# A change to a kernel

A Trainium2 kernel in Tile. Each change is traced through the code before it is run; then its result is given, and at the end why.

## The inputs

From the reference program:

~~~python
D_MODEL = 1024
BATCH = 1
SEQ = 1024
DEPTH = 1
MLSTM_HEADS = 4
MLSTM_WIDTH = D_MODEL
MLSTM_HEAD_DIM = MLSTM_WIDTH // MLSTM_HEADS
MLSTM_CHUNK = 128
CONV_WIDTH = 4
S5_WIDTH = D_MODEL // 2
S5_GROUP = 16
S5_GROUPS = S5_WIDTH // S5_GROUP
S5_STATE = 64
DT_MIN = 0.001
DT_MAX = 0.1
N_BRANCHES = 2
NORM_EPS = 1e-6
IN_TOTAL = 3 * MLSTM_WIDTH + 2 * MLSTM_HEADS + 2 * S5_WIDTH + N_BRANCHES * D_MODEL
kernel_name = "hybrid_mlstm_s5_gated_block"
_first_inputs = setup_inputs
_narrow_inputs = setup_inputs
~~~

The reference program's inputs, by name, type and shape:

~~~text
x: float32 [1, 1024, 1024]
norm_pre_g: float32 [1, 1024]
w_in: float32 [1, 1024, 6152]
conv_w: float32 [1, 4, 1024]
conv_b: float32 [1, 1024]
w_q: float32 [1, 4, 256, 256]
w_k: float32 [1, 4, 256, 256]
w_v: float32 [1, 4, 256, 256]
b_i: float32 [1, 4]
b_f: float32 [1, 4]
head_g: float32 [1, 1024]
skip_a: float32 [1, 1024]
w_a_out: float32 [1, 1024, 1024]
lam_re: float32 [1, 32, 64]
lam_im: float32 [1, 32, 64]
log_dt: float32 [1, 32]
B_re: float32 [1, 32, 64, 16]
B_im: float32 [1, 32, 64, 16]
C_re: float32 [1, 32, 16, 64]
C_im: float32 [1, 32, 16, 64]
D_skip: float32 [1, 32, 16]
w_glu: float32 [1, 512, 512]
b_glu: float32 [1, 512]
w_b_out: float32 [1, 512, 1024]
w_o: float32 [1, 1024, 1024]
norm_post_g: float32 [1, 1024]
~~~

## The kernel

This version passes the check below. Parts that the changes do not touch are left out, as marked.

~~~python
import math
from collections import deque
from contextlib import ExitStack
import concourse.bass as bass
import concourse.tile as tile
from concourse import mybir
from concourse._compat import with_exitstack
from concourse.masks import make_identity
F32 = mybir.dt.float32
F32R = mybir.dt.float32r
I32 = mybir.dt.int32
AF = mybir.ActivationFunctionType
ALU = mybir.AluOpType
PSUM = bass.MemoryType.PSUM
P = 128
L = 1024
D = 1024
KT = D // P
H = 4
DH = 256
NCH = 8
G = 32
GP = 16
NS = 64
NG = 16
TS = 8
DV = DH + 2
EPS = 1e-6
NEG = -1.0e30
OFF_U, OFF_Z, OFF_O, OFF_IF, OFF_UB, OFF_ZB, OFF_G = 0, 1024, 2048, 3072, 3080, 3592, 4104
@with_exitstack
def hybrid_block(ctx, tc, x, norm_pre_g, w_in, conv_w, conv_b, w_q, w_k, w_v, b_i, b_f, head_g,
# ... lines 33 to 36 left out
    V, A, PE, PL, SY = nc.vector, nc.scalar, nc.tensor, nc.gpsimd, nc.sync
    def sbpool(name, bufs=1):
        return tc.tile_pool(name=name, bufs=bufs, reuse_waits="tile")
    main = ctx.enter_context(sbpool("main"))
    wp = ctx.enter_context(sbpool("wp", 2))
    ps = ctx.enter_context(tc.tile_pool(name="ps", bufs=1, space=PSUM))
    def bank():
        return ps.tile([P, 512], F32, tag="pp", bufs=3, name="pp")
    def mbank():
        return ps.tile([P, 512], F32, tag="pm", bufs=5, name="pm")
    dscr = ctx.enter_context(tc.tile_pool(name="dscr", bufs=1, space=bass.MemoryType.DRAM))
    t1_d = dscr.tile([D, L], F32, name="t1_d")
    t2_d = dscr.tile([D, L], F32, name="t2_d")
    zb_d = dscr.tile([512, L], F32, name="zb_d")
    yg_d = dscr.tile([512, L], F32, name="yg_d")
    gb_d = dscr.tile([D, L], F32, name="gb_d")
    pa_d = dscr.tile([D, L], F32, name="pa_d")
    yh_d = dscr.tile([768, L], F32, name="yh_d")
    yl_d = dscr.tile([768, L], F32, name="yl_d")
    cs_d = dscr.tile([D, L], F32, name="cs_d")
    sz_d = dscr.tile([D, L], F32, name="sz_d")
    so_d = dscr.tile([L, D], F32, name="so_d")
    int_d = dscr.tile([32, P], F32, name="int_d")
    nm_d = dscr.tile([32, P], F32, name="nm_d")
    ident = main.tile([P, P], F32, name="ident")
    make_identity(nc, ident)
    halfm = main.tile([P, 8], F32, name="halfm")
    PL.memset(halfm, -0.5)
    pending = deque()
    def store(dst, src):
        pending.append(lambda: SY.dma_start(dst, src))
    stage2 = []
    early = []
    def defer(f, n=1):
        stage2.append([n, f])
    def step2():
        old = list(stage2)
        stage2.clear()
        for n, f in old:
            if n > 1:
                stage2.append([n - 1, f])
            else:
                f()
    def flush2():
        while stage2:
            step2()
    def tick():
        while pending:
            pending.popleft()()
    xh = [main.tile([P, L], F32R, tag=f"xh{k}", name=f"xh{k}") for k in range(KT)]
    xl = [main.tile([P, L], F32R, tag=f"xl{k}", name=f"xl{k}") for k in range(KT)]
    def dma_w(parts, kt, ncol):
        if ncol == 768:
            raws = []
            for c0, ps_ in ((0, parts[:2]), (512, parts[2:])):
                raw = wp.tile([P, kt, 256 * len(ps_)], F32, tag="wr", name="wr")
# ... lines 93 to 99 left out
        for k0 in range(0, kt, step):
            n = min(step, kt - k0)
            raw = wp.tile([P, n, ncol], F32, tag="wr", name="wr")
# ... lines 103 to 110 left out
    def split_w(kt, ncol, raws):
        wh = wp.tile([P, kt, ncol], F32R, tag="wh", name="wh")
        wl = wp.tile([P, kt, ncol], F32R, tag="wl", name="wl")
        for k0, n, raw, c0, w in raws:
            hi = wh[:, k0:k0 + n, c0:c0 + w]
            A.activation(hi, raw, AF.Copy)
            V.tensor_tensor(wl[:, k0:k0 + n, c0:c0 + w], raw, hi.bitcast(F32), op=ALU.subtract)
        return wh, wl
# ... lines 119 to 122 left out
    def plan(key, parts, kt, ncol):
        order.append((key, parts, kt, ncol))
    def fetch():
        if order and not raw_q:
            key, parts, kt, ncol = order.popleft()
            raw_q.append((key, kt, ncol, dma_w(parts, kt, ncol)))
    def pump():
        if not ready:
            fetch()
            if raw_q:
                key, kt, ncol, raws = raw_q.popleft()
                ready.append((key, split_w(kt, ncol, raws)))
        pending.append(fetch)
    def take(key, ahead=True):
        pump()
        k, w = ready.popleft()
        assert k == key, (k, key)
        if ahead:
            pump()
        return w
    def win_piece(off, n=256):
        return [w0[:, off:off + n]]
    def dot3(o, lh, ll, rh, rl, k, first, last):
        PE.matmul(o, lh, rh, start=first, stop=False)
        PE.matmul(o, lh, rl, start=False, stop=False)
        PE.matmul(o, ll, rh, start=False, stop=last)
    def proj_cm(o, w, mcol, rh, rl, sl, ks=None, first=True, last=True):
        wh, wl = w
        ks = list(range(len(rh))) if ks is None else ks
        for i, k in enumerate(ks):
            dot3(o, wh[:, i, mcol:mcol + P], wl[:, i, mcol:mcol + P], rh[k][:, sl], rl[k][:, sl], k,
                 first and i == 0, last and i == len(ks) - 1)
    def proj_tm(o, lhs_h, lhs_l, w, c0, n, nk):
        wh, wl = w
        for k in range(nk):
            dot3(o, lhs_h(k), lhs_l(k), wh[:, k, c0:c0 + n], wl[:, k, c0:c0 + n], k, k == 0,
                 k == nk - 1)
    HS = [slice(0, 512), slice(512, 1024)]
    fillers = deque()
    def run(u):
        tick()
        pre, body = u
        if pre:
            pre()
        if fillers and fillers[0][0]:
            fillers[0][0]()
            fillers[0] = (None,) + fillers[0][1:]
        while early:
            early.pop(0)()
        new = len(stage2)
        body()
        fresh = stage2[new:]
        del stage2[new:]
        step2()
        stage2.extend(fresh)
    def fill(n=1):
        for _ in range(n):
            if fillers:
                run(fillers.popleft())
    def unit(body, pre=None):
        return (pre, body)
    for i in range(1):
# ... lines 185 to 187 left out
    for i in range(1, 8):
        plan(("g", i), win_piece(OFF_G + 256 * i), KT, 256)
    for i in range(2):
        plan(("zb", i), win_piece(OFF_ZB + 256 * i), KT, 256)
    plan("glu", [w_glu[0]], 4, 512)
    for i in range(2):
        plan(("yb", i), [w_b_out[0][:, 512 * i:512 * i + 512]], 4, 512)
    for h in range(H):
        if h == 0:
            plan(("o", 0), [w0[:, OFF_O:OFF_O + 256], w0[:, OFF_IF:OFF_IF + 8]], KT, 264)
        else:
            plan(("o", h), win_piece(OFF_O + DH * h), KT, 256)
        plan(("u", h), win_piece(OFF_U + DH * h), KT, 256)
        plan(("z", h), win_piece(OFF_Z + DH * h), KT, 256)
        plan(("qkv", h), [w_q[0, h], w_k[0, h], w_v[0, h]], 2, 768)
    for i in range(4):
        plan(("ya", i), [w_a_out[0][0:768, 256 * i:256 * i + 256]], 6, 256)
    plan("ya3", [w_a_out[0][768:1024, :]], 2, 1024)
    for i in range(4):
        plan(("wo", i), [w_o[0][:, 256 * i:256 * i + 256]], KT, 256)
    pa = ExitStack()
    gp_ = pa.enter_context(sbpool("gp", 3))
    prep = ExitStack()
    xp = prep.enter_context(sbpool("xp", 8))
    ssx = xp.tile([P, NCH], F32, tag="ssx", bufs=1, name="ssx")
    def load_x(t):
        xt = xp.tile([P, D], F32, tag="xt", name="xt")
        SY.dma_start(xt, x[0, t * P:(t + 1) * P, :])
        return xt
    def norm_x(t, xt):
        s = ssx[:, t:t + 1]
        jk = xp.tile([P, D], F32, tag="junk", bufs=2, name="junk")
        A.activation(jk, xt, AF.Square, accum_out=s)
        PL.tensor_scalar(s, s, 1.0 / D, EPS, op0=ALU.mult, op1=ALU.add)
        PL.tensor_tensor(s, s, halfm[:, 0:1], op=ALU.pow)
        V.tensor_scalar(xt, xt, s, None, op0=ALU.mult)
    def evac_x(hf, k, pt):
        A.activation(xh[k][:, HS[hf]], pt, AF.Copy, scale=gpre[:, k:k + 1])
        V.scalar_tensor_tensor(xl[k][:, HS[hf]], pt, gpre[:, k:k + 1],
                               xh[k][:, HS[hf]].bitcast(F32), op0=ALU.mult, op1=ALU.subtract)
    def trans_x(hf, k, xts):
        pt = mbank()
        for t in range(4):
            PE.transpose(pt[:, t * P:(t + 1) * P], xts[t][:, k * P:(k + 1) * P], ident)
        evac_x(hf, k, pt)
    def spill_tanh(o, dst):
        t = gp_.tile([P, 512], F32, tag="tg", bufs=3, name="tg")
        A.activation(t, o, AF.Tanh, scale=0.5)
        store(dst, t)
    cur = {}
    def g_unit(i, m, hf):
        if m == 0 and hf == 0:
            cur["g"] = take(("g", i))
        o = bank()
        proj_cm(o, cur["g"], m * P, xh, xl, HS[hf])
        ct = 2 * i + m
        dst = (t1_d if ct < 8 else t2_d)[(ct % 8) * P:(ct % 8 + 1) * P, HS[hf]]
        spill_tanh(o, dst)
    def zb_unit(i, m, hf):
        if m == 0 and hf == 0:
            cur["zb"] = take(("zb", i))
        o = bank()
        proj_cm(o, cur["zb"], m * P, xh, xl, HS[hf])
        t = gp_.tile([P, 512], F32, tag="tg", bufs=3, name="tg")
        A.activation(t, o, AF.Tanh, scale=0.5)
        V.scalar_tensor_tensor(t, t, 1.0, o, op0=ALU.add, op1=ALU.mult)
        ct = 2 * i + m
        store(zb_d[ct * P:(ct + 1) * P, HS[hf]], t)
    xts = [load_x(t) for t in range(4)]
    NPAR = 68
    prow = xp.tile([NPAR, P], F32, tag="prow", bufs=1, name="prow")
    r0 = 0
    for src, n in ((norm_pre_g, 8), (conv_w, 32), (conv_b, 8), (head_g, 8), (skip_a, 8), (b_glu, 4)):
        src = src[0]
        src = src.rearrange("j (k p) -> (j k) p", p=P) if len(src.shape) == 2 else \
            src.rearrange("(k p) -> k p", p=P)
        SY.dma_start(prow[r0:r0 + n, :], src)
# ... lines 265 to 267 left out
    par = main.tile([P, NPAR], F32, name="par")
    gpre, cw, cb = par[:, 0:8], par[:, 8:40].rearrange("p (j k) -> p j k", j=4), par[:, 40:48]
    pts = [bank() if k < 3 else mbank() for k in range(KT)]
    for i in range(24):
        PE.transpose(pts[i % 4][:, :P], ident, ident)
    for t in range(4):
        norm_x(t, xts[t])
        for k in range(KT):
            PE.transpose(pts[k][:, t * P:(t + 1) * P], xts[t][:, k * P:(k + 1) * P], ident)
        if t == 2:
# ... lines 278 to 280 left out
    hg, sk, bgl = par[:, 48:56], par[:, 56:64], par[:, 64:68]
    for k in range(KT):
        evac_x(0, k, pts[k])
        if k == 1:
            pump()
    V.tensor_scalar(par[:, 48:64], par[:, 48:64], 0.25, None, op0=ALU.mult)
    V.tensor_scalar(bgl, bgl, 0.5, None, op0=ALU.mult)
    for t in range(4):
        norm_x(t + 4, xts2[t])
    run(unit(lambda: g_unit(0, 0, 0)))
    for k in range(4):
        trans_x(1, k, xts2)
    run(unit(lambda: g_unit(0, 1, 0)))
    for k in range(4, 8):
        trans_x(1, k, xts2)
    for m in range(2):
        run(unit(lambda: g_unit(0, m, 1)))
    prep.close()
    s5 = ExitStack()
    sp = s5.enter_context(sbpool("sp"))
    ut, u0s = {}, {}
    def b4k(name, shape, bufs=1, tag=None):
        return sp.tile(list(shape), F32, tag=tag or name, bufs=bufs, name=name)
    def ub_unit(pc, j):
        if j == 0:
            cur["ub"] = take(("ub", pc))
            for q in range(2):
                u0s[2 * pc + q] = b4k("u0", (P, 8, TS, NG), 4)
        o = bank()
        proj_tm(o[:, :256], lambda k: xh[k][:, j::TS], lambda k: xl[k][:, j::TS], cur["ub"], 0, 256,
                KT)
        for q in range(2):
            A.copy(u0s[2 * pc + q][:, :, j, :],
                   o[:, q * P:(q + 1) * P].rearrange("p (g m) -> p g m", m=NG))
    def ut_half(b, hb):
        if hb == 0:
            ut[b] = b4k("ut", (P, 8, P), 4)
        pt = mbank()
        for g in range(4):
            PE.transpose(pt[:, g * P:(g + 1) * P],
                         u0s[b][:, 4 * hb + g].rearrange("p j m -> p (j m)"), ident)
        A.copy(ut[b][:, 4 * hb:4 * hb + 4].rearrange("p g c -> p (g c)"), pt)
    ub_steps = deque((pc, j) for pc in range(2) for j in range(TS))
    def ubstep():
        if ub_steps:
            pc, j = ub_steps.popleft()
            run(unit(lambda: ub_unit(pc, j)))
            if pc and j % 2:
                ut_half(j // 4, j // 2 % 2)
    def small(name, shape=(P, GP)):
        return sp.tile(list(shape), F32, name=name, tag=name)
    prm = sp.tile([GP, 3, P], F32, name="prm", tag="w_i")
# ... lines 333 to 342 left out
    craw = sp.tile([P, 2, 2, P], F32, name="craw", tag="w_r")
# ... lines 344 to 352 left out
    for _ in range(4):
        ubstep()
    pt = mbank()
    for j in range(3):
        PE.transpose(pt[:, j * GP:(j + 1) * GP], prm[:, j, :], ident[:GP, :GP])
    lri = small("lri", (P, 3, GP))
    V.tensor_copy(lri.rearrange("p a b -> p (a b)"), pt[:, :3 * GP])
    lr, li, ld = lri[:, 0, :], lri[:, 1, :], lri[:, 2, :]
    pt = mbank()
    for j in range(2):
        for gh in range(2):
# ... lines 364 to 369 left out
    ubstep()
    def tt(o, a, b, op):
        V.tensor_tensor(o, a, b, op=op)
    def mul(o, a, b):
        tt(o, a, b, ALU.mult)
    magic = 12582912.0
    def pexp(o, a, n):
# ... lines 377 to 425 left out
    mul(tq, li, li)
    tt(den, den, tq, ALU.add)
    V.reciprocal(den, den)
    V.tensor_scalar(nr, a_r, -1.0, None, op0=ALU.add)
    mul(q_r, nr, lr)
    mul(tq, a_i, li)
    tt(q_r, q_r, tq, ALU.add)
    mul(q_r, q_r, den)
    mul(q_i, a_i, lr)
    mul(tq, nr, li)
    tt(q_i, q_i, tq, ALU.subtract)
    mul(q_i, q_i, den)
    ubstep()
    cm_t = [small("cm0", (P, GP * NG))]
    def cmul(o_r, o_i, xr, xi, yr, yi, t=None, t2=None):
# ... lines 441 to 448 left out
        mul(t, xi, yi)
        tt(o_r, o_r, t, ALU.subtract)
        t2 = t if t2 is None else t2
        mul(o_i, xr, yi)
        mul(t2, xi, yr)
        tt(o_i, o_i, t2, ALU.add)
    def bc(a, shape):
        return a.to_broadcast(shape)
# ... lines 457 to 480 left out
    for k in range(1, 10):
# ... lines 482 to 485 left out
        mul(tq, pi_, pi_)
        tt(nrm, nrm, tq, ALU.add)
        V.tensor_scalar(nrm, nrm, -0.5, 1.5, op0=ALU.mult, op1=ALU.add)
        mul(pr, pr, nrm)
# ... lines 490 to 492 left out
    eye2 = small("eye2", (32, NG))
    tt(eye2, ident[:32, 0:NG], ident[:32, NG:2 * NG], ALU.add)
    ddm = small("ddm", (32, GP, NG))
    mul(ddm, bc(dd.unsqueeze(2), [32, GP, NG]), bc(eye2.unsqueeze(1), [32, GP, NG]))
    for i in range(1, 8):
        for hf in range(2):
            for m in range(2):
                fillers.append(unit(lambda i=i, m=m, hf=hf: g_unit(i, m, hf)))
    for i in range(2):
        for hf in range(2):
            for m in range(2):
                fillers.append(unit(lambda i=i, m=m, hf=hf: zb_unit(i, m, hf)))
    st = {}
    fl = "p g c -> p (g c)"
    def s5_pre(b):
# ... lines 508 to 521 left out
        mul(tv, c_i, pi_)
        tt(v_r, v_r, tv, ALU.subtract)
        mul(v_n, c_n, pi_)
        mul(tv, c_i, pr_)
        tt(v_n, v_n, tv, ALU.subtract)
        ec_r, ec_i = b4k("ec_r", (P, 4, P)), b4k("ec_i", (P, 4, P))
        PL.memset(ec_r[:, :, 0:1], 1.0)
# ... lines 529 to 541 left out
    def s5_w(b):
        q = st[b]
        wt = b4k("wt", (P, 2, 4, P))
        for ri, w in enumerate(q["w"]):
            pt = mbank()
            for g in range(4):
                PE.transpose(pt[:, g * P:(g + 1) * P], w[:, g].rearrange("p s m -> p (s m)"), ident)
            A.copy(wt[:, ri].rearrange("p g c -> p (g c)"), pt)
        q["wt"] = wt
    def s5_k(b):
        q = st[b]
        v_r, v_n = q["v"]
        kp = mbank()
        for g in range(4):
            for ri, (bd, v) in enumerate(((bd_r, v_r), (bd_i, v_n))):
# ... lines 557 to 560 left out
        A.copy(kt_.rearrange("p g j n -> p (g j n)"), kp[:32, :])
        tt(kt_[:, :, 0, :], kt_[:, :, 0, :], ddm[:, 4 * b:4 * b + 4, :], ALU.add)
        m0 = q["m0"]
        PL.memset(m0, 0.0)
# ... lines 565 to 568 left out
    def s5_x(b):
        q = st[b]
        xr, xi = mbank(), mbank()
        for g in range(4):
            for b2 in range(2):
# ... lines 574 to 584 left out
        mul(zt2, xr, ei)
        tt(zr, zr, zt, ALU.add)
        tt(zi, zi, zt2, ALU.subtract)
        rf = q["rho"].rearrange(fl)
        V.tensor_tensor_scan(zr, rf, zr, 0.0, op0=ALU.mult, op1=ALU.add)
# ... lines 590 to 597 left out
        mul(t_a, zis, eis)
        tt(s_r[:, :, 1:], s_r[:, :, 1:], t_a, ALU.subtract)
        mul(s_i[:, :, 1:], zrs, eis)
        mul(t_b, zis, ers)
        tt(s_i[:, :, 1:], s_i[:, :, 1:], t_b, ALU.add)
        q["s"] = (s_r, s_i)
    def s5_y(b):
# ... lines 605 to 608 left out
        ysb = b4k("ysb", (P, TS, 8, NG), 4, "u0")
        yps = [mbank() for _ in range(2)]
        for g in range(4):
            for b2 in range(2):
# ... lines 613 to 624 left out
    def s5_out(b):
        ysb = st[b]["y"]
        yg = b4k("yg", (P, L), 4, "u0")
        for th_ in range(2):
            pt = mbank()
            for t in range(4):
                PE.transpose(pt[:, t * P:(t + 1) * P],
                             ysb[:, 4 * th_ + t].rearrange("p g n -> p (g n)"), ident)
            A.activation(yg.rearrange("p (c t) -> p t c", t=TS)[:, 4 * th_:4 * th_ + 4, :],
                         pt.rearrange("p (t c) -> p t c", t=4), AF.Gelu_apprx_tanh)
        store(yg_d[b * P:(b + 1) * P, :], yg)
    ubstep()
    s5_pre(0)
    while ub_steps:
        ubstep()
    fill(1)
    for j in range(2):
        ut_half(2, j)
    fill(1)
    for b in range(4):
        s5_w(b)
        s5_k(b)
        fill(1)
        if b == 0:
            for j in range(2):
                ut_half(3, j)
            fill(1)
        s5_x(b)
        if b < 3:
            s5_pre(b + 1)
        fill(3)
        s5_y(b)
        fill(2)
        s5_out(b)
        fill(1 if b else 0)
    s5.close()
    fill(2)
    tick()
    gl = ExitStack()
    gq = gl.enter_context(sbpool("gq"))
    yg, ygh, ygl = [], [], []
    for k in range(4):
        a = gq.tile([P, L], F32, name=f"yg{k}")
        SY.dma_start(a, yg_d[k * P:(k + 1) * P, :])
        hi = gq.tile([P, L], F32R, name=f"ygh{k}")
        lo = gq.tile([P, L], F32R, name=f"ygl{k}")
        A.activation(hi, a, AF.Copy)
        V.tensor_tensor(lo, a, hi.bitcast(F32), op=ALU.subtract)
        yg.append(a)
        ygh.append(hi)
        ygl.append(lo)
    ybh = [gq.tile([P, L], F32R, name=f"ybh{k}") for k in range(4)]
    ybl = [gq.tile([P, L], F32R, name=f"ybl{k}") for k in range(4)]
    aux = {}
    def load_aux(key, src):
        t = gq.tile([P, 512], F32, tag="aux", bufs=4, name="aux")
        SY.dma_start(t, src)
        aux[key] = t
    def glu_unit(m, hf):
        if m == 0 and hf == 0:
            cur["glu"] = take("glu")
        zt_ = aux.pop((0, m, hf))
        o = bank()
        proj_cm(o, cur["glu"], m * P, ygh, ygl, HS[hf])
        t = gp_.tile([P, 512], F32, tag="tg", bufs=3, name="tg")
        A.activation(t, o, AF.Tanh, scale=0.5, bias=bgl[:, m:m + 1])
        V.scalar_tensor_tensor(t, t, 1.0, yg[m][:, HS[hf]], op0=ALU.add, op1=ALU.mult)
        mul(t, t, zt_)
        A.activation(ybh[m][:, HS[hf]], t, AF.Copy)
        tt(ybl[m][:, HS[hf]], t, ybh[m][:, HS[hf]].bitcast(F32), ALU.subtract)
    def yb_unit(i, m, hf):
        if m == 0 and hf == 0:
            cur["yb"] = take(("yb", i))
        ct = 4 * i + m
        t2 = aux.pop((1, ct, hf))
        o = bank()
        proj_cm(o, cur["yb"], m * P, ybh, ybl, HS[hf])
        V.scalar_tensor_tensor(t2, t2, 1.0, o, op0=ALU.add, op1=ALU.mult)
        store(gb_d[ct * P:(ct + 1) * P, HS[hf]], t2)
    fill(2)
    tick()
    for hf in range(2):
        for m in range(4):
            fillers.append(unit(lambda m=m, hf=hf: glu_unit(m, hf),
                                lambda m=m, hf=hf: load_aux((0, m, hf), zb_d[m * P:(m + 1) * P, HS[hf]])))
    for i in range(2):
        for hf in range(2):
            for m in range(4):
                ct = 4 * i + m
                fillers.append(unit(lambda i=i, m=m, hf=hf: yb_unit(i, m, hf),
                                    lambda ct=ct, hf=hf: load_aux((1, ct, hf), t2_d[ct * P:(ct + 1) * P, HS[hf]])))
    while fillers:
        fill()
    tick()
    gl.close()
# ... lines 720 to 722 left out
    def ht(shape, name, bufs, dt_=F32):
        return hp.tile(list(shape), dt_, tag=name, bufs=bufs, name=name)
    def const(shape, name):
        return hp.tile(list(shape), F32, name=name, tag=name)
# ... lines 727 to 730 left out
    PL.memset(tri, 1.0)
    PL.affine_select(tri, tri, pattern=[[1, P]], compare_op=ALU.is_ge, fill=0.0, base=0,
                     channel_multiplier=-1)
    msk = const((P, P), "msk")
    PL.memset(msk, 0.0)
    PL.affine_select(msk, msk, pattern=[[1, P]], compare_op=ALU.is_ge, fill=NEG, base=0,
                     channel_multiplier=-1)
    onc = const((P, 1), "onc")
# ... lines 739 to 741 left out
    def o_unit(h, c):
        if c == 0:
            cur["o"] = take(("o", h), h == 0)
        n = 264 if h == 0 else 256
        o = bank()
        cs = slice(c * P, (c + 1) * P)
        proj_tm(o[:, :n], lambda k: xh[k][:, cs], lambda k: xl[k][:, cs], cur["o"], 0, n, KT)
        t = ht((P, DH), "sow", 2)
        A.activation(t, o[:, :DH], AF.Tanh, scale=0.5)
        store(so_d[cs, h * DH:(h + 1) * DH], t)
        if h == 0:
            tt(gall[:, :, c], o[:, 256:264], bif, ALU.add)
        if c == NCH - 1:
            cur["u"] = take(("u", h))
    aT = {}
    def gates_1():
# ... lines 758 to 773 left out
    def gates_2():
        lf, ig = aT["lf"], aT["ig"]
        pb = mbank()
        PE.matmul(pb[:, 0:32], tri, lf, start=True, stop=True)
        b_t, a_t = const((P, 32), "g_b"), const((P, 32), "g_a")
        A.copy(b_t, pb[:, 0:32])
        tt(a_t, ig, b_t, ALU.subtract)
        aT["a"], aT["b"] = a_t, b_t
    def gates_3():
        lf, a_t = aT["lf"], aT["a"]
        p2 = mbank()
        PE.transpose(p2[:32, :P], a_t, ident)
        cm = ht((32, P), "hr", 5)
        at_ = ht((32, P), "hr", 5)
        V.tensor_copy(at_, p2[:32, :P])
        V.tensor_tensor_scan(cm, at_, at_, NEG, op0=ALU.max, op1=ALU.max)
        aT["cm"] = cm
    def gates_4():
        lf, cm = aT["lf"], aT["cm"]
        p3 = mbank()
        PE.transpose(p3[:1, 0:32], cm[:, P - 1:P], ident[:32, :32])
        p4 = mbank()
        PE.matmul(p4[:1, 0:32], onc, lf, start=True, stop=True)
        rows = const((1, 3, 32), "g_rows")
# ... lines 798 to 805 left out
    def gates_5():
        rows, cm, b_t = aT["rows"], aT["cm"], aT["b"]
        p5 = mbank()
        PE.matmul(p5[:32, 0:1], rows[:, 2, :], onc[0:1, :], start=True, stop=True)
        mp = const((32, 1), "g_mp")
        V.tensor_copy(mp, p5[:32, 0:1])
        M = ht((32, P), "hr", 5)
# ... lines 813 to 820 left out
    def gates_6():
        M, b_t = aT["M"], aT["b"]
        p6 = mbank()
        PE.transpose(p6[:, 0:32], M, ident[:32, :32])
        eb = const((P, 32), "g_eb")
        tt(eb, p6[:, 0:32], b_t, ALU.add)
        A.activation(eb, eb, AF.Exp, scale=-1.0)
        aT["E"] = eb
    dts, its = {}, {}
    def decay_load(h, q):
        r0 = 8 * h + 4 * q
        d_ = ht((P, 4, P), "dec", 2)
        SY.dma_start(d_, nm_d[r0:r0 + 4, :].partition_broadcast(P))
        i_ = ht((P, 4, P), "int", 2)
        SY.dma_start(i_, int_d[r0:r0 + 4, :].partition_broadcast(P))
        dts[h, q], its[h, q] = d_, i_
    def decay(h, q):
        r0 = 8 * h + 4 * q
        d_ = dts[h, q]
        tt(d_, d_, bc(msk.unsqueeze(1), [P, 4, P]), ALU.add)
        for c in range(4):
            A.activation(d_[:, c, :], d_[:, c, :], AF.Exp, bias=aT["a"][:, r0 + c:r0 + c + 1])
    csk, szt, uhl, chl = {}, {}, {}, {}
    halo = {}
    def u_unit(h, m, hf):
        o = bank()
        proj_cm(o, cur["u"], m * P, xh, xl, HS[hf])
        ct = 2 * h + m
        hi, lo = ht((P, 512), "hlh", 5, F32R), ht((P, 512), "hll", 5, F32R)
        A.activation(hi, o, AF.Copy)
        tt(lo, o, hi.bitcast(F32), ALU.subtract)
        uhl[h, m, hf] = (hi, lo)
        acc = ht((P, 512), "t2k", 5)
        A.activation(acc, o, AF.Identity, scale=cw[:, 3, ct:ct + 1], bias=cb[:, ct:ct + 1])
        if hf == 0:
            hl_ = ht((P, 4), "halo", 4)
            V.tensor_copy(hl_[:, 0:3], o[:, 509:512])
            halo[h, m] = hl_
        for j in (2, 1, 0):
            s = 3 - j
            V.scalar_tensor_tensor(acc[:, s:], o[:, :512 - s], cw[:, j, ct:ct + 1], acc[:, s:],
                                   op0=ALU.mult, op1=ALU.add)
            if hf == 1:
                V.scalar_tensor_tensor(acc[:, :s], halo[h, m][:, 3 - s:3], cw[:, j, ct:ct + 1],
                                       acc[:, :s], op0=ALU.mult, op1=ALU.add)
        defer(lambda: u_act(h, m, hf, acc), 2 if h == 0 and m == 0 and hf else 1)
    def u_act(h, m, hf, acc):
        ct = 2 * h + m
        t = ht((P, 512), "t2k", 5)
        A.activation(t, acc, AF.Tanh, scale=0.5)
        V.scalar_tensor_tensor(acc, t, 1.0, acc, op0=ALU.add, op1=ALU.mult)
        hi, lo = ht((P, 512), "hlh", 5, F32R), ht((P, 512), "hll", 5, F32R)
        A.activation(hi, acc, AF.Copy)
        PL.tensor_tensor(lo, acc, hi.bitcast(F32), op=ALU.subtract)
        chl[h, m, hf] = (hi, lo)
        PL.tensor_scalar(t, acc, sk[:, ct:ct + 1], 0.0, op0=ALU.mult, op1=ALU.add)
        store(cs_d[ct * P:(ct + 1) * P, HS[hf]], t)
    def z_unit(h, m, hf):
        if m == 0 and hf == 0:
            cur["z"] = take(("z", h), False)
        o = bank()
        proj_cm(o, cur["z"], m * P, xh, xl, HS[hf])
        t = ht((P, 512), "t2k", 5)
        A.activation(t, o, AF.Tanh, scale=0.5)
        V.scalar_tensor_tensor(t, t, 1.0, o, op0=ALU.add, op1=ALU.mult)
        ct = 2 * h + m
        store(sz_d[ct * P:(ct + 1) * P, HS[hf]], t)
        if m and hf:
            pump()
    qt, kt, vt = {}, {}, {}
    def v_unit(h, hf):
        w = cur["qkv"]
        if hf == 0:
            pump()
        vh, vl = ht((P, 4, DV), "vh", 2, F32R), ht((P, 4, DV), "vl", 2, F32R)
        PL.memset(vh[:, :, DH:DH + 1].bitcast(F32), 1.0)
        PL.memset(vh[:, :, DH + 1:DV].bitcast(F32), 0.0)
        PL.memset(vl[:, :, DH:DV].bitcast(F32), 0.0)
        for c in range(0, 4, 2):
            o = mbank()
            for j in range(2):
                cs = slice((c + j) * P, (c + j + 1) * P)
                proj_tm(o[:, j * DH:(j + 1) * DH], lambda k: uhl[h, k, hf][0][:, cs],
                        lambda k: uhl[h, k, hf][1][:, cs], w, 2 * DH, DH, 2)
            o = o.rearrange("p (c d) -> p c d", c=2)
            A.activation(vh[:, c:c + 2, :DH], o, AF.Copy)
            tt(vl[:, c:c + 2, :DH], o, vh[:, c:c + 2, :DH].bitcast(F32), ALU.subtract)
        vt[h, hf] = (vh, vl)
    def qk_unit(h, hf, which):
        if hf == 0 and which == 0:
            cur["qkv"] = take(("qkv", h), False)
        w = cur["qkv"]
        r = ht((P, 2, 512), "qk"[which], 1)
        for m in range(2):
            o = bank()
            proj_cm(o, w, which * DH + m * P, [chl[h, k, hf][0] for k in range(2)],
                    [chl[h, k, hf][1] for k in range(2)], slice(0, 512))
            A.activation(r[:, m, :], o, AF.Copy, scale=0.5 if which == 0 else 0.5 / 16.0)
        (qt if which == 0 else kt)[h, hf] = r
        if which and hf:
            pump()
    hst = {}
    def load_so(h, c):
        t = ht((P, DH), "so", 3)
        SY.dma_start(t, so_d[c * P:(c + 1) * P, h * DH:(h + 1) * DH])
        so[h, c] = t
    def load_cz(h, hf):
        for m in range(2):
            ct = 2 * h + m
            for dst, src in ((csk, cs_d), (szt, sz_d)):
                t = ht((P, 512), "cz", 4)
                SY.dma_start(t, src[ct * P:(ct + 1) * P, HS[hf]])
                dst[h, m, hf] = t
    def attn_a(h, c):
        hf, cl = c // 4, c % 4
        sl = slice(cl * P, (cl + 1) * P)
        q_, k_ = qt[h, hf], kt[h, hf]
        d_, i_ = dts[h, hf], its[h, hf]
        sc = mbank()
        for m in range(2):
            PE.matmul(sc[:, :P], k_[:, m, sl], q_[:, m, sl], start=m == 0, stop=m == 1)
        s_, sh, sl_ = ht((P, P), "sT", 1), ht((P, P), "sTh", 2, F32R), ht((P, P), "sTl", 2, F32R)
        mul(s_, sc[:, :P], d_[:, cl, :])
        qh = ql = ksh = ksl = None
        if c > 0:
            q2 = ht((P, 2, P), "q2", 1)
            qh, ql = ht((P, 2, P), "q2h", 2, F32R), ht((P, 2, P), "q2l", 2, F32R)
            mul(q2, q_[:, :, sl], bc(i_[:, cl, :].unsqueeze(1), [P, 2, P]))
        A.activation(sh, s_, AF.Copy)
        if c < NCH - 1:
            pt = mbank()
            for m in range(2):
                PE.transpose(pt[:, m * P:(m + 1) * P], k_[:, m, sl], ident)
            ksh, ksl = ht((P, DH), "ksh", 2, F32R), ht((P, DH), "ksl", 2, F32R)
            A.activation(ksh, pt[:, :DH], AF.Copy, scale=d_[:, cl, P - 1:P])
        if c > 0:
            A.activation(qh, q2, AF.Copy)
        tt(sl_, s_, sh.bitcast(F32), ALU.subtract)
        if c < NCH - 1:
            V.scalar_tensor_tensor(ksl, pt[:, :DH], d_[:, cl, P - 1:P], ksh.bitcast(F32),
                                   op0=ALU.mult, op1=ALU.subtract)
        if c > 0:
            tt(ql, q2, qh.bitcast(F32), ALU.subtract)
        hst[h, c] = (sh, sl_, qh, ql, ksh, ksl)
    ctm = {}
    def attn_b(h, c):
        hf, cl = c // 4, c % 4
# ... lines 968 to 973 left out
        if c < NCH - 1:
            for m in range(2):
                pc = mbank()
                ms = slice(m * P, (m + 1) * P)
                dot3(pc[:, :DV], ksh[:, ms], ksl[:, ms], vh, vl, 0, True, True)
                if c == 0:
                    A.copy(cf[:, m, :], pc[:, :DV])
                else:
                    V.scalar_tensor_tensor(cf[:, m, :], cf[:, m, :], its[h, hf][:, cl, P - 1:P],
                                           pc[:, :DV], op0=ALU.mult, op1=ALU.add)
        o = mbank()
        dot3(o[:, :DV], sh, sl_, vh, vl, 0, True, c == 0)
        if c > 0:
# ... lines 987 to 997 left out
        V.tensor_scalar(rd[:, cl:cl + 1], o[:, DH:DH + 1], -1.0, aT["E"][:, r:r + 1], op0=ALU.mult,
                        op1=ALU.max)
        tt(rd[:, cl:cl + 1], o[:, DH:DH + 1], rd[:, cl:cl + 1], ALU.max)
        V.reciprocal(rd[:, cl:cl + 1], rd[:, cl:cl + 1])
        hr = ht((P, DH), "hr", 5)
# ... lines 1003 to 1006 left out
        if c < NCH - 1:
            tt(cl_, cf, ch_.bitcast(F32), ALU.subtract)
            ctm["hl"] = (ch_, cl_)
        defer(lambda: attn_ss(c, sg, hr, hrs, rd, ss))
    def attn_ss(c, sg, hr, hrs, rd, ss):
        cl = c % 4
        A.activation(sg, hr, AF.Square, scale=rd[:, cl:cl + 1], accum_out=ss[:, cl:cl + 1])
        if cl == 3:
            PL.tensor_scalar(ss, ss, 0.25 / DH, EPS, op0=ALU.mult, op1=ALU.add)
            PL.tensor_tensor(ss, ss, halfm[:, 0:4], op=ALU.pow)
            PL.tensor_tensor(ss, ss, rd, op=ALU.mult)
            early.append(lambda: attn_c(hrs, ss))
    yh, yl = {}, {}
    def attn_c(hrs, ss):
        for c in range(4):
            V.tensor_scalar(hrs[c], hrs[c], ss[:, c:c + 1], None, op0=ALU.mult)
        hst["n"] = hrs
    def attn_d(h, hf):
        hrs = hst.pop("n")
        ts_ = []
        for m in range(2):
            ct = 2 * h + m
            pt = mbank()
            for c in range(4):
                PE.transpose(pt[:, c * P:(c + 1) * P], hrs[c][:, m * P:(m + 1) * P], ident)
            t = ht((P, 512), "t2k", 5)
            V.scalar_tensor_tensor(t, pt, hg[:, ct:ct + 1], csk.pop((h, m, hf)), op0=ALU.mult,
                                   op1=ALU.add)
            mul(t, t, szt.pop((h, m, hf)))
            ts_.append(t)
        defer(lambda: attn_e(h, hf, ts_))
    def attn_e(h, hf, ts_):
        outs = []
        for m in range(2):
            ct = 2 * h + m
            if h < H - 1:
                outs.append((ht((P, 512), "t2k", 5, F32R), ts_[m].bitcast(F32R)))
            else:
                outs.append((yh[ct][:, HS[hf]], yl[ct][:, HS[hf]]))
            A.activation(outs[m][0], ts_[m], AF.Copy)
        for m in range(2):
            ct = 2 * h + m
            hi, lo = outs[m]
            PL.tensor_tensor(lo, ts_[m], hi.bitcast(F32), op=ALU.subtract)
            if h < H - 1:
                store(yh_d[ct * P:(ct + 1) * P, HS[hf]], hi.bitcast(F32))
                store(yl_d[ct * P:(ct + 1) * P, HS[hf]], lo.bitcast(F32))
    ysteps = deque()
    def alloc_y(hf):
        for k in range(KT):
            yh[k], yl[k] = xh[k], xl[k]
        ysteps.extend((k, hf) for k in range(6))
    def ystep(n):
        for _ in range(min(n, len(ysteps))):
            k, hf = ysteps.popleft()
            SY.dma_start(yh[k][:, HS[hf]].bitcast(F32), yh_d[k * P:(k + 1) * P, HS[hf]])
            SY.dma_start(yl[k][:, HS[hf]].bitcast(F32), yl_d[k * P:(k + 1) * P, HS[hf]])
    yaux = {}
    def ya_pre(ct, hf, pool=None):
        rs = slice(ct * P, (ct + 1) * P)
        pool, a, b, n = (hp, "hlh", "hll", 5) if pool is None else (pool, "ft", "fpa", 5)
        t1 = pool.tile([P, 512], F32, tag=a, bufs=n, name="y_t1")
        SY.dma_start(t1, t1_d[rs, HS[hf]])
        gb = pool.tile([P, 512], F32, tag=b, bufs=n, name="y_gb")
        SY.dma_start(gb, gb_d[rs, HS[hf]])
        yaux[ct, hf] = (t1, gb)
    def ya_unit(i, m, hf):
        if m == 0 and hf == 0:
            cur["ya"] = take(("ya", i), i > 0)
        ct = 2 * i + m
        rs = slice(ct * P, (ct + 1) * P)
        t1, gb = yaux.pop((ct, hf))
        o = bank()
        proj_cm(o, cur["ya"], m * P, yh, yl, HS[hf], ks=list(range(6)))
        V.scalar_tensor_tensor(t1, t1, 1.0, o, op0=ALU.add, op1=ALU.mult)
        V.scalar_tensor_tensor(gb, gb, 0.25, t1, op0=ALU.mult, op1=ALU.add)
        store(pa_d[rs, HS[hf]], gb)
    def proj_units(h):
        us = []
        for hf in range(2):
            for m in range(2):
                us.append(lambda m=m, hf=hf: u_unit(h, m, hf))
        os_ = [lambda c=c: o_unit(h, c) for c in range(NCH)]
        zs = [lambda m=m, hf=hf: z_unit(h, m, hf) for hf in range(2) for m in range(2)]
        return us, os_, zs
    def qkv_units(h):
        r = []
        for hf in range(2):
            r.append(lambda hf=hf: v_unit(h, hf))
            r.append(lambda hf=hf: qk_unit(h, hf, 0))
            r.append(lambda hf=hf: qk_unit(h, hf, 1))
        return r
    us, os_, zs = proj_units(0)
    qs = qkv_units(0)
    for f in os_:
        run(unit(f))
    gates_1()
    mix = [us[0], zs[0], us[1], zs[1], zs[2], zs[3], us[2], qs[1], qs[2], us[3], qs[0], qs[3]]
    gates = {1: gates_2, 2: gates_3, 3: gates_4, 4: gates_5, 5: gates_6, 10: lambda: decay(0, 0)}
    seq = [(f, gates.get(i)) for i, f in enumerate(mix)]
    for f, g in seq:
        run(unit(f))
        if g:
            g()
        if g is gates_6:
            decay_load(0, 0)
            decay_load(0, 1)
    for h in range(H):
        qk1 = [unit(f) for f in qs[4:]]
        if h < H - 1:
            us, os_, zs = proj_units(h + 1)
            qs = qkv_units(h + 1)
            late = [qs[1], us[2], qs[2], us[3], qs[0], qs[3]]
            mix = os_ + [us[0], zs[0], us[1], zs[1], zs[2], zs[3]]
            fillers.extend(unit(f) for f in mix)
            for f in reversed(qk1):
                fillers.insert(6, f)
        else:
            alloc_y(1)
            late = []
            for i in range(3):
                for hf in range(2):
                    for m in range(2):
                        fillers.append(unit(lambda i=i, m=m, hf=hf: ya_unit(i, m, hf),
                                            lambda ct=2 * i + m, hf=hf: ya_pre(ct, hf)))
            for f in reversed(qk1):
                fillers.insert(4, f)
        load_so(h, 0)
        load_so(h, 1)
        if h == H - 1:
            for i in range(2):
                fillers[i][0]()
                fillers[i] = (None,) + fillers[i][1:]
        ystep(3)
        fill(1)
        attn_a(h, 0)
        for c in range(NCH):
            if c == 1 or c == 6:
                load_cz(h, c // 4)
            if c == 6 and h == H - 2:
                alloc_y(0)
            fill()
            ystep(3)
            if c < NCH - 1:
                attn_a(h, c + 1)
            if c == 5:
                attn_d(h, 0)
            attn_b(h, c)
            if c < NCH - 2:
                load_so(h, c + 2)
            if c % 4 == 3 and h < H - 1:
                decay_load(h + 1, c // 4)
            if c == 5 and h < H - 1:
                decay(h + 1, 0)
            if c == 1:
                decay(h, 1)
            if c == 2:
                fill(2)
            elif c % 4 != 3 if h < H - 1 else c == 4:
                fill()
        if h == H - 1:
            fill(2)
            attn_d(h, 1)
        for i, f in enumerate(late):
            run(unit(f))
            if i == 2:
                attn_d(h, 1)
        while fillers:
            fill()
        tick()
    flush2()
    hb_.close()
    fp = ctx.enter_context(sbpool("fp"))
    gpo = fp.tile([P, D], F32, name="gpo")
    SY.dma_start(gpo, norm_post_g[0].partition_broadcast(P))
    mh, ml = {}, {}
    maux = {}
    def mg_pre(ct, hf):
        rs = slice(ct * P, (ct + 1) * P)
        t1 = fp.tile([P, 512], F32, tag="ft", bufs=5, name="ft")
        SY.dma_start(t1, t1_d[rs, HS[hf]])
        pr = fp.tile([P, 512], F32, tag="fpa", bufs=5, name="fpa")
        SY.dma_start(pr, pa_d[rs, HS[hf]])
        maux[ct, hf] = (t1, pr)
    def mg_unit(ct, hf):
        if ct == 0 and hf == 0:
            cur["ya3"] = take("ya3", False)
        t1, pr = maux.pop((ct, hf))
        o = bank()
        proj_cm(o, cur["ya3"], ct * P, yh, yl, HS[hf], ks=[6, 7])
        V.scalar_tensor_tensor(t1, t1, 1.0, o, op0=ALU.add, op1=ALU.mult)
        tt(t1, t1, pr, ALU.add)
        mh[ct, hf] = fp.tile([P, 512], F32R, name=f"mh{ct}{hf}")
        ml[ct, hf] = fp.tile([P, 512], F32R, name=f"ml{ct}{hf}")
        A.activation(mh[ct, hf], t1, AF.Copy)
        defer(lambda: tt(ml[ct, hf], t1, mh[ct, hf].bitcast(F32), ALU.subtract))
    ob, xres = {}, {}
    sso = fp.tile([P, NCH, 4], F32, name="sso")
    def wo_unit(i, t):
        if t == 0:
            cur["wo"] = take(("wo", i), i > 0)
        if i == 0:
            ob[t] = main.tile([P, D], F32, tag=f"xh{t}", name=f"ob{t}")
            xres[t] = main.tile([P, D], F32, tag=f"xl{t}", name=f"xr{t}")
        if i == 1:
            SY.dma_start(xres[t], x[0, t * P:(t + 1) * P, :])
        hf = t // 4
        sl = slice((t % 4) * P, (t % 4 + 1) * P)
        o = bank()
        proj_tm(o[:, :256], lambda k: mh[k, hf][:, sl], lambda k: ml[k, hf][:, sl], cur["wo"], 0, 256,
                KT)
        cs = slice(256 * i, 256 * (i + 1))
        jk = fp.tile([P, 256], F32, tag="fjk", bufs=2, name="fjk")
        A.activation(jk, o[:, :256], AF.Square, accum_out=sso[:, t, i:i + 1])
        mul(ob[t][:, cs], o[:, :256], gpo[:, cs])
        if i == 3:
            s = fp.tile([P, 1], F32, tag="fs", bufs=4, name="fs")
            V.tensor_reduce(s, sso[:, t, :], axis=mybir.AxisListType.X, op=ALU.add)
            PL.tensor_scalar(s, s, 1.0 / D, 4.0 * EPS, op0=ALU.mult, op1=ALU.add)
            PL.tensor_tensor(s, s, halfm[:, 0:1], op=ALU.pow)
            for q in range(2):
                qs_ = slice(512 * q, 512 * q + 512)
                V.scalar_tensor_tensor(ob[t][:, qs_], ob[t][:, qs_], s, xres[t][:, qs_],
                                       op0=ALU.mult, op1=ALU.add)
                store(out[0, t * P:(t + 1) * P, qs_], ob[t][:, qs_])
    def mgf(ct, hf):
        fillers.append(unit(lambda: mg_unit(ct, hf), lambda: mg_pre(ct, hf)))
    def yaf(m, hf):
        fillers.append(unit(lambda: ya_unit(3, m, hf), lambda: ya_pre(6 + m, hf, fp)))
    yaf(0, 0)
    mgf(0, 0)
    yaf(1, 0)
    mgf(1, 0)
    mgf(2, 0)
    yaf(0, 1)
    mgf(3, 0)
    mgf(4, 0)
    yaf(1, 1)
    for ct in range(5, KT):
        mgf(ct, 0)
    for ct in range(KT):
        mgf(ct, 1)
    fill(9)
    pump()
    fill(5)
    for t in range(4):
        run(unit(lambda: wo_unit(0, t)))
        fill(2)
    pump()
    for t in range(4, 8):
        run(unit(lambda: wo_unit(0, t)))
    for i in range(1, 4):
        for t in range(NCH):
            run(unit(lambda: wo_unit(i, t)))
    tick()
_INS = ["x", "norm_pre_g", "w_in", "conv_w", "conv_b", "w_q", "w_k", "w_v", "b_i", "b_f", "head_g",
        "skip_a", "w_a_out", "lam_re", "lam_im", "log_dt", "B_re", "B_im", "C_re", "C_im", "D_skip",
        "w_glu", "b_glu", "w_b_out", "w_o", "norm_post_g"]
_OUTS = [((1, 1024, 1024), "float32")]
def kernel(**inputs):
    import numpy as _np
    import concourse.bacc as _bacc
    import concourse.tile as _tile
    from concourse import mybir as _mybir
    from concourse.bass_utils import run_bass_kernel_spmd as _run
    nc = _bacc.Bacc("TRN2", target_bir_lowering=False, num_devices=1)
    arrays, args = {}, []
    for name in _INS:
        a = _np.ascontiguousarray(inputs[name])
        arrays[f"in_{name}_dram"] = a
        args.append(nc.dram_tensor(f"in_{name}_dram", a.shape, _mybir.dt.from_np(a.dtype),
                                   kind="ExternalInput").ap())
    for i, (shape, dtype) in enumerate(_OUTS):
        d = _mybir.dt.from_np(_np.dtype(dtype))
        args.append(nc.dram_tensor(f"out_{i}_dram", shape, d, kind="ExternalOutput").ap())
    with _tile.TileContext(nc) as tc:
        hybrid_block(tc, *args)
    r = _run(nc, [arrays], core_ids=[0])
    return r.results[0]["out_0_dram"]
~~~

## The check

Each version is built for the chip and then run in the instruction-level simulator with its race detector on. The run must end, and the outputs must be finite and agree with the reference within bounds. A version can fail by a data race, a semaphore race, a deadlock, NaN or inf, wrong values, a read of memory that it has not written, or a refusal by the build. The simulator fills memory that was never written with NaN and refuses most reads of bytes that still belong to an earlier tile. Tile gives a tile its slot at its first write; tiles of one tag take their slots in the order in which the code first writes them, while other ready work may be reordered; a deadlock over slots is found when the kernel is built. The race detector takes semaphore waits and drains, with what follows from them, as order. Queue order serves between TensorE's matmuls and transposes, except in the row-tile case below; on another engine it does not order a compute instruction's write after an earlier compute instruction's read, whatever the distance. It also counts as data races, when nothing orders them, two engines on one PSUM bank and 32-partition quadrant, reads included; two matmuls from different row tiles of one tiling mode into one bank and quadrant; and two Pool instructions in which different Q7 cores both read or both write the same 16 partitions, the cores being counted from each operand's start partition. A wait on an engine's compute instruction covers its earlier compute instructions. Most reads of SBUF or PSUM bytes last written under another tensor's name are refused, padding included.

## Change 1, to the kernel above

~~~diff
--- before.py
+++ after.py
@@ -897,7 +897,7 @@
         PL.memset(vh[:, :, DH + 1:DV].bitcast(F32), 0.0)
         PL.memset(vl[:, :, DH:DV].bitcast(F32), 0.0)
         for c in range(0, 4, 2):
-            o = mbank()
+            o = bank() if hf else mbank()
             for j in range(2):
                 cs = slice((c + j) * P, (c + j + 1) * P)
                 proj_tm(o[:, j * DH:(j + 1) * DH], lambda k: uhl[h, k, hf][0][:, cs],
@@ -1122,7 +1122,6 @@
             for f in reversed(qk1):
                 fillers.insert(6, f)
         else:
-            alloc_y(1)
             late = []
             for i in range(3):
                 for hf in range(2):
@@ -1130,15 +1129,15 @@
                         fillers.append(unit(lambda i=i, m=m, hf=hf: ya_unit(i, m, hf),
                                             lambda ct=2 * i + m, hf=hf: ya_pre(ct, hf)))
             for f in reversed(qk1):
-                fillers.insert(4, f)
+                fillers.insert(3, f)
         load_so(h, 0)
         load_so(h, 1)
         if h == H - 1:
             for i in range(2):
                 fillers[i][0]()
                 fillers[i] = (None,) + fillers[i][1:]
-        ystep(3)
-        fill(1)
+        if h < H - 1:
+            fill()
         attn_a(h, 0)
         for c in range(NCH):
             if c == 1 or c == 6:
@@ -1162,7 +1161,7 @@
                 decay(h, 1)
             if c == 2:
                 fill(2)
-            elif c % 4 != 3 if h < H - 1 else c == 4:
+            elif c % 4 != 3 if h < H - 1 else c in (4, 6):
                 fill()
         if h == H - 1:
             fill(2)
@@ -1171,6 +1170,9 @@
             run(unit(f))
             if i == 2:
                 attn_d(h, 1)
+            if i == 4 and h == H - 2:
+                alloc_y(1)
+                ystep(6)
         while fillers:
             fill()
         tick()
@@ -1199,12 +1201,12 @@
         mh[ct, hf] = fp.tile([P, 512], F32R, name=f"mh{ct}{hf}")
         ml[ct, hf] = fp.tile([P, 512], F32R, name=f"ml{ct}{hf}")
         A.activation(mh[ct, hf], t1, AF.Copy)
-        defer(lambda: tt(ml[ct, hf], t1, mh[ct, hf].bitcast(F32), ALU.subtract))
+        defer(lambda: PL.tensor_tensor(ml[ct, hf], t1, mh[ct, hf].bitcast(F32), op=ALU.subtract))
     ob, xres = {}, {}
     sso = fp.tile([P, NCH, 4], F32, name="sso")
     def wo_unit(i, t):
         if t == 0:
-            cur["wo"] = take(("wo", i), i > 0)
+            cur["wo", i] = take(("wo", i), i > 1)
         if i == 0:
             ob[t] = main.tile([P, D], F32, tag=f"xh{t}", name=f"ob{t}")
             xres[t] = main.tile([P, D], F32, tag=f"xl{t}", name=f"xr{t}")
@@ -1213,7 +1215,7 @@
         hf = t // 4
         sl = slice((t % 4) * P, (t % 4 + 1) * P)
         o = bank()
-        proj_tm(o[:, :256], lambda k: mh[k, hf][:, sl], lambda k: ml[k, hf][:, sl], cur["wo"], 0, 256,
+        proj_tm(o[:, :256], lambda k: mh[k, hf][:, sl], lambda k: ml[k, hf][:, sl], cur["wo", i], 0, 256,
                 KT)
         cs = slice(256 * i, 256 * (i + 1))
         jk = fp.tile([P, 256], F32, tag="fjk", bufs=2, name="fjk")
@@ -1233,29 +1235,27 @@
         fillers.append(unit(lambda: mg_unit(ct, hf), lambda: mg_pre(ct, hf)))
     def yaf(m, hf):
         fillers.append(unit(lambda: ya_unit(3, m, hf), lambda: ya_pre(6 + m, hf, fp)))
-    yaf(0, 0)
-    mgf(0, 0)
-    yaf(1, 0)
-    mgf(1, 0)
-    mgf(2, 0)
-    yaf(0, 1)
-    mgf(3, 0)
-    mgf(4, 0)
-    yaf(1, 1)
-    for ct in range(5, KT):
-        mgf(ct, 0)
-    for ct in range(KT):
-        mgf(ct, 1)
-    fill(9)
+    todo = deque((ct, hf) for hf in range(2) for ct in range(KT))
+    for m, hf in ((0, 0), (1, 0), (0, 1), (1, 1)):
+        yaf(m, hf)
+        mgf(*todo.popleft())
+        mgf(*todo.popleft())
+    for ct, hf in todo:
+        mgf(ct, hf)
+    fill(10)
     pump()
-    fill(5)
+    fill(2)
     for t in range(4):
         run(unit(lambda: wo_unit(0, t)))
         fill(2)
     pump()
+    run(unit(lambda: wo_unit(1, 0)))
     for t in range(4, 8):
         run(unit(lambda: wo_unit(0, t)))
-    for i in range(1, 4):
+    pump()
+    for t in range(1, 8):
+        run(unit(lambda: wo_unit(1, t)))
+    for i in range(2, 4):
         for t in range(NCH):
             run(unit(lambda: wo_unit(i, t)))
     tick()
~~~

### Trace

1. The diff, hunk by hunk.
- `v_unit`: for hf=1 the output tile comes from tag "pp" (3 banks) instead of "pm" (5 banks).
- h==3 setup: `alloc_y(1)` is removed there, and `qk1` is inserted at filler index 3 instead of 4.
- Start of each h: `ystep(3)` is removed, and the leading fill runs only for h<3.
- Loop fills for h==3: extra ones at c in (4, 6) instead of c == 4.
- `late` loop: at i==4 of h==2, `alloc_y(1)` and `ystep(6)` load halves HS[1] of `xh0..5` and `xl0..5`.
- `mg_unit`: the deferred subtraction into `ml` moves from Vector to Pool.
- `wo_unit`: weights are kept under `cur["wo", i]`, with look-ahead only for i > 1.
- Tail: new filler order, `fill(10)`, `pump()`, `fill(2)`, then wo units. `wo_unit(1, 0)` runs before `wo_unit(0, 4..7)`.

2. `v_unit` on "pp". Each [P,512] F32 tile fills one 2 KiB bank. The two `proj_tm` groups (j=0, then j=1) use columns 0:256 and 256:512 one after the other. The second start flag clears the bank's written-bits once group 0 is complete, and the data stays, as the Trainium skill's PSUM page says of `first_mm`. Each tile is read by `A.activation` and `tt` before the unit ends, so three slots rotate. Closed.

3. Does `ystep(6)` overwrite x data that is still needed? For h=2 the fillers number 14+2=16. The fills are 1 before the loop, 8 in it, 2 at c=2, and 5 at c=0,1,4,5,6, which makes 16. So every o and z unit of head 3 is traced before `late`. `late` is q0, us[2], k0, us[3], v0, v1. The last reader of `xh[...][HS[1]]` is us[3] at i=3, and the loads come after i=4. The HS[0] loads at c=6 follow fill 14, which is zs[1], the last hf=0 reader. Closed.

4. Are the `yh_d` rows for ct=4,5, hf=1 stored before those loads? `attn_d(2,1)` follows late i=2 and defers `attn_e`. The `step2()` in the run for i=3 executes it and queues the stores. `tick()` at the start of run i=4 issues them. `ystep(6)` comes next, so the program order is store, then load, and Tile orders the two. Closed.

5. h=3 fillers: 12 ya units plus 2 qk units, 14 in all. Fills: c0 takes index 0, c1 index 1, c2 index 2. `attn_a(3,3)` follows, and then `fill(2)` takes indices 3 and 4, the qk units. Tag "q" has one slot, and its old tile's last reader is `attn_a(3,3)`, already traced. `attn_a(3,4)` at c=3 finds `qt[3,1]`. Remaining fills: c3 1, c4 2, c5 1, c6 2, c7 1, then `fill(2)`, for a total of 14. Closed.

6. Weights around that move. The `pump()` in the second qk unit splits ("ya",1) while ("ya",0) still has one unit to run. The two "wh" slots hold qkv(3) and ya0, and every reader of qkv(3) is already traced, so ya1 takes its slot. ya2 is split by `take(("ya",1), True)` after ya0's last unit. For "hlh" (5 slots), when index 2 is prefetched two chl tiles, index 1's tile and the new one are live, which is 4. No deadlock here.

7. Pool subtraction: `ml` F32R, `t1` F32, `mh` bitcast F32, all in SBUF. The Trainium skill's PSUM page forbids Pool only PSUM operands, and there is none. `u_act` and `attn_e` use the same operand forms. Legal.

8. Tail order. The first list entries are: 0 ya(0,0), 1 mg(0,0), 2 mg(1,0), 3 ya(1,0), 4 mg(2,0), 5 mg(3,0), 6 ya(0,1), 7 mg(4,0), 8 mg(5,0), 9 ya(1,1), 10 mg(6,0), 11 mg(7,0), and then mg(0,1) to mg(7,1). `fill(10)` ends after index 9. `fill(2)` runs mg(6,0) and mg(7,0), and the next unit is `wo_unit(0, 0)`.

9. Is `ml[7,0]` written before that unit reads it? `mg_unit` only creates `ml[ct, hf]`; its sole write is inside `defer(lambda: PL.tensor_tensor(ml[ct, hf], ...))`. In `run`, the order is `new = len(stage2)`, `body()`, `fresh = stage2[new:]`, `del stage2[new:]`, `step2()`, `stage2.extend(fresh)`.
- Run of mg(7,0): on entry `stage2` holds mg(6,0)'s item. The body adds mg(7,0)'s. `step2()` writes `ml[6,0]`, and mg(7,0)'s item is put back.
- Run of `wo_unit(0, 0)`: `tick()` drains only `pending`, `early` is empty, and `pre` is None. Then `body()` executes with `ml[7,0]`'s item still in `stage2`.
- That body calls `proj_tm` with `lambda k: ml[k, hf][:, sl]`, hf=0, nk=KT=8. At k=7, `PE.matmul(o, ll, rh, ...)` reads `ml[7,0][:, 0:128]`.
- Only after the body does `step2()` issue the Pool write.

10. Could something else flush it? `flush2()` stands before `hb_.close()`, and `pump()` touches weights only. Before the change, `fill(9)` and `fill(5)` ran 14 units, so mg(0,1) and mg(1,1) stood between mg(7,0) and the first wo unit and their `step2()` wrote `ml[7,0]`. Now no unit stands between. `ml70` has its own name and so its own tag, so no earlier tile of that tag supplies its bytes. Tile derives dependencies from traced order, so the later Pool write becomes a write after the read. The matmul reads a tile that nothing has written.

11. Remaining tail. mg(0,1) to mg(7,1) run through four `fill(2)` calls. mg(7,1)'s deferred write is issued in the run of `wo_unit(1, 0)`, which reads hf=0 only, and `wo_unit(0, 4)` comes after it. wo1 is split after all mg units have used ya3, wo2 after `wo_unit(0, 7)`, and wo3 inside `take(("wo",2), True)`, so two "wh" slots suffice. `xres[0]` is created at i=0 before its load at i=1. These close.

12. Weighing. The moved loads, the filler positions and the weight slots hold. The fault in steps 9 and 10 is fixed in program order and met on every schedule: the first wo unit reads `ml[7,0]` before its only write. Its nature is a read of never-written memory. NaN in the output would be a consequence, but the read itself comes first. The forecast is a failure by reading unwritten memory.

Verdict before the run: it reads memory that it has not written, or goes out of bounds (chance of passing: 3 in 100).

### Result

The version read memory that it had not written, or went out of bounds.

~~~text
RuntimeError: Attempt to read data for sbuf tensor ml70_9225 (id: 1160) accessed memory that's potentially conflicting with
  - k_8394 (line 724, id: 1024)
~~~

## Trying a fix

Steps 9 and 10 found this fault. `ml70_9225` is the tile `ml[7,0]`; with no write of its own, its bytes still belong to `k_8394`, made at the message's line 724, the `ht` tile of tag "k". The tail's `fill(2)` set it off.

~~~diff
--- before.py
+++ after.py
@@ -1245,5 +1245,5 @@
     fill(10)
     pump()
-    fill(2)
+    fill(3)
     for t in range(4):
         run(unit(lambda: wo_unit(0, t)))
~~~

`fill(3)` puts mg(0,1) between mg(7,0) and `wo_unit(0, 0)`, so its `step2()` issues the Pool write of `ml[7,0]` first. Seven fillers remain: three pairs and one, all run before wo1 is split. mg(7,1)'s write still falls in the run of `wo_unit(1, 0)`, before `wo_unit(0, 4)`. Live "ft" tiles stay at about three of five. The remaining risk is a later fault hidden behind this read. Chance of passing: 91 in 100.

The patched version passed the check.

The run confirms that one unit between mg(7,0) and `wo_unit(0, 0)` cures the fault in the simulator; the patched version was not run on a chip. It tests no other hunk alone. The patch gives up starting the wo units directly after mg(7,0): mg(0,1) goes first, and the fourth `fill(2)` in the loop then finds one filler. A `flush2()` before that loop would also issue the write in time.

## Why change 1 failed

The rule that decides is in the code and in how Tile orders work: dependencies follow traced order, so a write traced after a read cannot feed it, whatever the schedule. The refusal comes from the check's rule on bytes last written under another tensor's name. Before the change, `fill(9)` and `fill(5)` protected these lines, by leaving mg(0,1) and mg(1,1) behind mg(7,0).

A chip would be harmed (not run): in the first 128 rows, the first 256 output columns would take the k=7 term of their low-part product from stale bytes, and the row's sum of squares in `sso` would carry the error into the scale of all its columns.

The trace in hindsight. The forecast was right, and by the real cause. Step 9 decided it, and step 10 correctly found that 14 units formerly ran.

Step 12 is false where it says "a read of never-written memory": the tile was unwritten, but its bytes held an earlier tile's data. NaN from that read was therefore not the expected consequence.

The recounts hold: 16 fills for h=2, 14 for h=3, four live "hlh" tiles, and the tail list. The pass of the patched version agrees with the closed steps on the moved loads, the Pool subtraction and the weight slots, though it tests none of them alone. The deciding steps 9 and 10 rest on printed lines; step 5 also takes it that the left-out lines of `attn_b` do not read `qt`.

To carry over. When units are reordered or a fill count is lowered around a one-unit deferral queue, check that another unit, or a flush of the queue, still comes between the unit that defers a write and the first one that reads its tile.
